# A change to a kernel

A Trainium2 kernel in raw Bass. Each change is traced through the code before it is run; then its result is given, and at the end why.

## The inputs

From the reference program:

~~~python
D_MODEL = 1024
BATCH = 1
SEQ = 256
DEPTH = 4
DEC_BATCH = 8
DEC_SEQ = 8
PAST_LEN = 2048
PAGE_SIZE = 128
F32 = jnp.float32
N_MIXERS = 3
N_A = (DEPTH + 2) // N_MIXERS
N_B = (DEPTH + 1) // N_MIXERS
N_C = DEPTH // N_MIXERS
EXPAND = 2
BRANCH = EXPAND * D_MODEL
CONV_W = 4
EPS = 1e-6
LRU_WIDTH = BRANCH
LRU_BLOCKS = 8
LRU_BLOCK = LRU_WIDTH // LRU_BLOCKS
LRU_C = 8.0
SSD_HEAD_DIM = 64
SSD_HEADS = BRANCH // SSD_HEAD_DIM
SSD_STATE = 128
SSD_GROUPS = 8
SSD_CONV_DIM = BRANCH + 2 * SSD_GROUPS * SSD_STATE
SSD_CHUNK = 128
HGRN_KEY_DIM = 128
HGRN_HEADS = BRANCH // HGRN_KEY_DIM
HGRN_VAL_DIM = BRANCH // HGRN_HEADS
HGRN_CHUNK = 16
N_MEM = 256
X_HEADS = 4
X_HEAD_DIM = D_MODEL // X_HEADS
kernel_name = 'hybrid_rglru_ssd_hgrn2_memxattn_step'
~~~

The reference program's inputs, by name, type and shape:

~~~text
x_prompt: float32 [1, 256, 1024]
x_sample: float32 [8, 8, 1024]
mem_prompt: float32 [1, 256, 1024]
state_rglru_conv: float32 [2, 8, 3, 2048]
state_rglru_h: float32 [2, 8, 2048]
state_ssd_conv: float32 [1, 8, 3, 4096]
state_ssd: float32 [1, 8, 32, 64, 128]
state_hgrn: float32 [1, 8, 16, 128, 128]
cache_mem_k: float32 [4, 8, 256, 4, 256]
cache_mem_v: float32 [4, 8, 256, 4, 256]
norm_g: float32 [4, 4, 1024]
mem_norm_g: float32 [4, 1024]
rg_w_in: float32 [2, 1024, 4096]
rg_conv_w: float32 [2, 4, 2048]
rg_conv_b: float32 [2, 2048]
rg_w_a: float32 [2, 8, 256, 256]
rg_b_a: float32 [2, 2048]
rg_w_x: float32 [2, 8, 256, 256]
rg_b_x: float32 [2, 2048]
rg_lambda: float32 [2, 2048]
rg_w_out: float32 [2, 2048, 1024]
ssd_w_in: float32 [1, 1024, 6176]
ssd_conv_w: float32 [1, 4, 4096]
ssd_conv_b: float32 [1, 4096]
ssd_dt_bias: float32 [1, 32]
ssd_a_log: float32 [1, 32]
ssd_d: float32 [1, 32]
ssd_norm_g: float32 [1, 2048]
ssd_w_out: float32 [1, 2048, 1024]
hg_w_in: float32 [1, 1024, 8192]
hg_lower_bounds: float32 [4, 2048]
hg_norm_g: float32 [1, 2048]
hg_w_out: float32 [1, 2048, 1024]
x_w_q: float32 [4, 1024, 1024]
x_w_k: float32 [4, 1024, 1024]
x_w_v: float32 [4, 1024, 1024]
x_w_o: float32 [4, 1024, 1024]
~~~

## The kernel

This version passes the check below. Parts that the changes do not touch are left out, as marked.

~~~python
from contextlib import ExitStack
import concourse.bass as bass
from concourse import mybir
F32 = mybir.dt.float32
F32R = mybir.dt.float32r
ALU = mybir.AluOpType
ACT = mybir.ActivationFunctionType
AX = mybir.AxisListType.X
P = 128
D = 1024
KD = D // P
BR = 2 * D
SEQ = 256
NB = 8
NL = 8
NS = NB * NL
NT = SEQ + NS
DEPTH = 4
NMEM = 256
# ... lines 20 to 23 left out
EXT = SEQ + 3 + NB * SEG
CV = EXT - 3
SC = SEQ + 3
SLOTS = 4
HALVES = 4
# ... lines 29 to 68 left out
    def did(self, ins):
        ins.then_inc(self.sem, 1)
        self.count.n += 1
# ... lines 72 to 75 left out
def trunk(nc, A, RES):
    with ExitStack() as ctx:
        def sb(name, shape, dt=F32):
            return ctx.enter_context(nc.sbuf_tensor(name, shape, dt))
        sems = {}
        shared = {"lam_abs": ("par_read", 1, 2), "lb_diff": ("par_read", 1, 3), "sd_sel": ("par_read", 1, 4),
                  "sd_dt_abs": ("par_read", 1, 5), "sd_dta": ("par_read", 1, 6),
                  "lb_exp": ("lam_exp", 1, 1), "sd_dth_read": ("lam_exp", 1, 2), "sd_dt_exp": ("lam_exp", 1, 3),
                  "sd_a": ("lam_exp", 1, 4), "sd_sums_read": ("lam_exp", 1, 5),
                  "sd_dth_full": ("pro_full", 1, 14), "sd_dt_full": ("pro_full", 1, 15), "sd_sums_full": ("pro_full", 1, 16), "yt_full": ("pro_full", 1, 17),
# ... lines 86 to 99 left out
        def past(name, n):
            _, scale, base = shared.get(name, (name, 1, 0))
            if scale > 1:
                n = n * scale
            return S(name), (n + base if base else n)
        def S(name):
            name = shared.get(name, (name,))[0]
            if name not in sems:
                sems[name] = ctx.enter_context(nc.semaphore(name))
            return sems[name]
        X = sb("X", [P, KD, NT])
        with ExitStack() as layout:
            Hh, Hl = (layout.enter_context(nc.sbuf_tensor(name, [P, KD, NT], F32R)) for name in ("Hh", "Hl"))
        cache_area = sb("cache_area", [P, 2 * KD * NT])
        memn = sb("memn", [P, KD, NMEM])
# ... lines 115 to 117 left out
        wh = sb("wh", [P, HALVES, 8, P], F32R)
        ident, ones, upper = sb("ident", [P, P]), sb("ones", [P, P]), sb("upper", [P, P])
# ... lines 120 to 124 left out
        par = sb("par", [P, 6, P])
        smallc = sb("smallc", [P, 512])
# ... lines 127 to 130 left out
        with ExitStack() as layout:
            def lay(name, shape, dt=F32):
                return layout.enter_context(nc.sbuf_tensor(name, shape, dt))
# ... lines 134 to 141 left out
        with ExitStack() as layout:
            layout.enter_context(nc.sbuf_tensor("hg_below", [P, HG_PARTS], F32))
# ... lines 144 to 146 left out
        ps = ctx.enter_context(nc.psum_tensor("ps", [P, 8, 512], F32))
# ... lines 148 to 164 left out
        eps_c, tiny_c, zero_c = smallc[:, 0:1], smallc[:, 1:2], smallc[:, 2:3]
        lb, oml = smallc[:, 176:192], smallc[:, 192:208]
        dcol = smallc[:, 208:224]
        rgc = smallc[:, 16:176].rearrange("p (c l t) -> p c l t", c=5, l=2)
        dtb, alog = smallc[:, 224:256], smallc[:, 256:288]
        landed = [S(f"w_landed{s}") for s in range(SLOTS)]
        hi_ready, lo_ready, used = S("w_hi_ready"), S("w_lo_ready"), S("w_used")
# ... lines 172 to 205 left out
            return pairs if n < 7 else last_rows
        def gates_of(wa, wx, g):
            def f(dst, q):
                h, k = q // 2, q % 2
# ... lines 210 to 215 stand in the diff
        hg_A, hg_eA = sb("hg_A", [P, 4, 9])[:], sb("hg_eA", [P, 4, 9])[:]
        hg_eg, hg_en = sb("hg_eg", [P, 2, 8])[:], sb("hg_en", [P, 2, 8])[:]
        hg_eA = [hg_eA, smallc[:, 208:244].rearrange("p (r a) -> p r a", r=4)]
        hg_eg = [hg_eg, smallc[:, 352:368].rearrange("p (h b) -> p h b", h=2)]
# ... lines 220 to 224 left out
        w_rg = lambda l: A["rg_w_in"][l]
        w_ssd, w_hg = A["ssd_w_in"][0], A["hg_w_in"][0]
        block = ctx.enter_context(nc.Block())
        c = carver(2 * KD * NT)
        x_rows, mem_rows, par_rows = c(3, D), c(2, D), c(6, P)
# ... lines 230 to 236 left out
        rg_so, rg_hist, rg_fix = c(2, P), c(2, P), c(2, NB)
# ... lines 238 to 252 left out
        sd_dth, sd_sel = sd_yo2[:, 0, :], smallc[:, 448:480]
# ... lines 254 to 260 left out
        hg_kt, hg_kx = c(2, P), par[:, 3, :]
# ... lines 262 to 264 left out
        hg_s1 = [c(P), smallc[:, 384:512]]
# ... lines 266 to 285 left out
        at_m = smallc[:, 288:352].rearrange("p (a b) -> p a b", b=8)
# ... lines 287 to 293 left out
        def _(sp):
            blocks = Count()
            def put(load):
                m = blocks.n
                slot = m % SLOTS
                if m >= SLOTS:
                    sp.wait_ge(used, blocks.at() * 2 - 2 * (SLOTS - 1))
                for q in (1, 2, 3, 0):
# ... lines 302 to 318 stand in the diff
                cols = bass.ds(i * 256, 256)
                sp.wait_ge(*past("rg_so_ready", 8 * l + i + 1))
                flat = rg_so.rearrange("p t c -> p (t c)")
# ... lines 322 to 328 left out
            def rg(l):
                wa, wx, w, wo = A["rg_w_a"][l], A["rg_w_x"][l], w_rg(l), A["rg_w_out"][l]
                def hist(i):
                    cols = bass.ds(i * 256, 256)
                    if i:
                        sp.wait_ge(*past("rg_ht_full", 8 * l + i))
                    flat = rg_hist.rearrange("p t c -> p (t c)")
                    sp.dma_start(flat[0:24, :], A["state_rglru_conv"][l].rearrange("b k c -> (b k) c")[:, cols]).then_inc(S("rg_hist_in"), 16)
                    sp.dma_start(flat[24:32, :], A["state_rglru_h"][l][:, cols]).then_inc(S("rg_hist_in"), 16)
# ... lines 338 to 346 left out
                sp.wait_ge(*past("h_ready", KD * (1 if l == 0 else 7)))
                if l == 0:
                    sp.wait_ge(*past("pro_full", 14))
                hist(0)
                put(gates_of(wa, wx, 0))
# ... lines 352 to 359 stand in the diff
                        u(i + 1)
                    else:
                        put(out_of(wo, 0))
# ... lines 363 to 368 stand in the diff
                    put(out_of(wo, n))
                    if n == 2:
                        rg_store(l, 5)
# ... lines 372 to 375 left out
            def ssd():
                st = A["state_ssd"][0].rearrange("b (g t h) p n -> g t (h p) b n", t=2, h=2)
# ... lines 378 to 398 left out
                def hist(i):
# ... lines 400 to 402 left out
                    for c0, n, at in ((BR + i * P, P, 0), (BR + 1024 + i * P, P, P), (i * 256, 256, 256)):
                        sp.dma_start(flat[0:24, at:at + n], A["state_ssd_conv"][0].rearrange("b k c -> (b k) c")[:, c0:c0 + n]).then_inc(S("sd_hist_in"), 16)
                def out(p, b):
                    put(part_of(A["ssd_w_out"][0], 512 * p, 512 * b))
                for i in range(GROUPS):
# ... lines 408 to 413 left out
                    if i == 0:
                        sp.wait_ge(*past("h_ready", 3 * KD))
# ... lines 416 to 438 left out
            def hg():
                st = A["state_hgrn"][0].rearrange("b (g t) k v -> g t k b v", t=2)
                so = RES["hs_s"][0].rearrange("b (g t) k v -> g t k b v", t=2)
                sq = RES["hs_p"][0, 0].rearrange("(g t) k v -> g k t v", t=2)
                w = A["hg_w_out"][0]
# ... lines 444 to 460 left out
                sp.wait_ge(*past("h_ready", 5 * KD))
# ... lines 462 to 481 left out
            def attention(layer, stores=None):
                def cache(n):
                    b, half = n % 16 // 2, n % 2
                    src = A["cache_mem_k" if n < 16 else "cache_mem_v"][layer, b, half * P:(half + 1) * P].rearrange("m h d -> m (h d)")
# ... lines 486 to 488 left out
                for h in range(XH):
                    put(cols_of(A["x_w_k"][layer], h * 256))
# ... lines 491 to 499 left out
                def values(layer, h0=0):
                    for h in range(h0, XH):
                        put(cols_of(A["x_w_v"][layer], h * 256))
                def query(h):
                    put(cols_of(A["x_w_q"][layer], h * 256))
                if layer == 0:
                    values(0)
# ... lines 507 to 526 left out
                sp.wait_ge(*past("h_ready", KD * (2 * layer + 2)))
# ... lines 528 to 535 left out
                if not last:
                    put(cols_of(A["x_w_v"][layer + 1], 0))
                for h in range(4 if last else 3):
                    put(cols_of(A["x_w_o"][layer], h * 256))
                for n in range(CACHED, 32):
                    cache(n)
                if not last:
                    put(cols_of(A["x_w_o"][layer], 768))
                    values(layer + 1, 1)
# ... lines 545 to 550 left out
            sp.dma_start(RES["y_p"][0].rearrange("(a p) d -> p a d", p=P), x_rows[:, 0:2, :]).then_inc(S("out_y"), 16)
            sp.dma_start(RES["y_s"].rearrange("b l d -> (b l) d"), x_rows[64:128, 2, :]).then_inc(S("out_y"), 16)
# ... lines 553 to 561 left out
        def _(pe):
            units = Count()
            fresh = []
            def halves(n=1):
                pe.wait_ge(hi_ready, parted(units.at(n)))
                pe.wait_ge(lo_ready, parted(units.at(n)))
            def done(mm, n=1):
                mm.then_inc(used, n)
                units.n += n
            def high(half, j):
                assert units.n % 2 == half
                return wh[:, parted(units.n) % HALVES, j]
            def low(half, j):
                assert units.n % 2 == half
                return wl[:, units.n // 2 % SLOTS, j, half * P:(half + 1) * P]
            def pair():
                n = parted(units.n) % HALVES
                return lambda k: wh[:, n:n + 2, k, :]
# ... lines 580 to 582 left out
            def three(out, wi, mh, ml, start, stop):
                pe.matmul(out, high(*wi), mh, start=start, stop=False)
                pe.matmul(out, high(*wi), ml, start=False, stop=False)
                return pe.matmul(out, low(*wi), mh, start=False, stop=stop)
            def project(bank, half, mh=Hh, ml=Hl, n=NT):
                pe.wait_ge(hi_ready, parted(units.at(1)))
                for k in range(8):
                    if fresh:
                        pe.wait_ge(*past("h_ready", fresh[0] + k + 1))
                    pe.matmul(ps[:, bank, 0:n], high(half, k), mh[:, k, 0:n], start=(k == 0), stop=False)
                    pe.matmul(ps[:, bank, 0:n], high(half, k), ml[:, k, 0:n], start=False, stop=False)
                fresh.clear()
                pe.wait_ge(lo_ready, parted(units.at(1)))
                for k in range(8):
                    mm = pe.matmul(ps[:, bank, 0:n], low(half, k), mh[:, k, 0:n], start=False, stop=(k == 7))
                done(mm)
            def sum_square(n, bank, k, width=NT):
                pe.wait_ge(*past("sq_ready", n * KD + k + 1))
                mm = pe.matmul(ps[:, bank, 0:width], ones[:], SQ[:, k, 0:width], start=(k == 0), stop=(k == KD - 1))
                if k == KD - 1:
                    mm.then_inc(S("ssq_full"), 1)
            def sum_squares(n, bank, width=NT):
                for k in range(KD):
                    sum_square(n, bank, k, width)
            def sum_added(n, bank, upto, rest=()):
                pe.wait_ge(*past("sq_added", upto))
                mm = pe.matmul(ps[:, bank, 0:NT], ones[:], SQ[:, 0], start=True, stop=not rest)
                for k in rest:
                    pe.wait_ge(*past("sq_ready", n * KD + k + 1))
# ... lines 612 to 635 stand in the diff
                def take_u(i):
                    if g0 + i:
                        pe.wait_ge(*past("rg_u_in", g0 + i))
                        pe.wait_ge(*past("rg_ht_read", g0 + i))
                    project(0, 0)
                    pe.wait_ge(*past("rg_hist_in", 32 * (g0 + i + 1)))
                    project(1, 1)
                    for t in range(2):
                        mm = pe.transpose(ps[:, 1, 320 + 32 * t:352 + 32 * t], rg_hist[0:32, t, :], ident[0:32, 0:32])
                    mm.then_inc(S("rg_ht_full"), 1)
                def take_gate(i):
                    if g0 + i:
                        pe.wait_ge(*past("rg_gate_read", g0 + i))
                    project(2, 0)
                    project(3, 1)
                def turn_pack(i, bank):
                    pe.wait_ge(*past("rg_pack_ready", g0 + i + 1))
                    for t in range(2):
                        mm = pe.transpose(ps[0:36, bank, t * P:(t + 1) * P], rg_pack[i % 2][:, t, :], ident[:])
                    mm.then_inc(S("rg_so_full"), 1)
                def take_ri(i):
# ... lines 657 to 665 left out
                    for m in range(2):
# ... lines 667 to 670 left out
                        done(mm)
                def take_out(n):
# ... lines 673 to 679 left out
                    done(mm)
                def take_last(half):
                    halves()
                    pe.wait_ge(*past("rg_o_ready", g0 + GROUPS))
                    for t in range(4):
                        for k in range(2):
                            mm = three(ps[:, 4 * half + t, 0:NT], (half, 2 * t + k), Oh16[:, 14 + k, :], Ol16[:, 14 + k, :], False, k == 1)
# ... lines 687 to 697 stand in the diff
                take_ri(0)
                for i in range(1, GROUPS):
                    take_gate(i)
                    if i >= 2:
                        pe.wait_ge(*past("rg_ri_read", g0 + i))
                        turn_pack(i - 2, 4)
                    if i < GROUPS - 1:
                        take_u(i + 1)
# ... lines 706 to 723 left out
            def ssd():
                fresh.append(2 * KD)
# ... lines 726 to 749 left out
                def take_bc(i, half):
# ... lines 751 to 761 left out
                    for t in range(4):
                        mm = pe.transpose(ps[:, 1, 320 + 24 * t:344 + 24 * t], sd_hist[0:24, t, :], ident[0:24, 0:24])
# ... lines 764 to 780 left out
                def turn(j):
# ... lines 782 to 788 left out
                    for T in range(2):
                        for t in range(2):
                            mm = pe.transpose(ps[:, 4, (2 * T + t) * P:(2 * T + t + 1) * P], sd_f[:, 2 + t, T * P:(T + 1) * P], ident[:])
                    mm.then_inc(S("sd_xt_full"), 1)
                    for t in range(3):
                        mm = pe.transpose(ps[:, 5, t * P:(t + 1) * P], sd_f[:, (2, 3, 0)[t], NT - P:NT], ident[:])
                    mm.then_inc(S("sd_xs_full"), 1)
                    for T in range(2):
                        mm = pe.transpose(ps[:, 6, T * P:(T + 1) * P], sd_f[:, 0, T * P:(T + 1) * P], ident[:])
# ... lines 798 to 800 left out
                    pe.matmul(ps[64:P, 7, 256:320], sd_f[:, 0, SEQ:NT], sd_f[:, 1, SEQ:NT], start=True, stop=True).then_inc(S("sd_cb_full"), 1)
                def decays(j):
                    def dta(T, h, n, rows=slice(0, P)):
                        return sd_ta[rows, 1, T, 4 * j + h:4 * j + h + 1].broadcast_to([rows.stop - rows.start, n])
# ... lines 805 to 814 left out
                def turn_states(j):
                    for n, reads in enumerate((("sd_seg0_ready",), (), ("sd_seg1_ready", "sd_eo1_read"), ("sd_seg2_ready", "sd_eo2_read"))):
# ... lines 817 to 820 left out
                        for b in range(4):
                            mm = pe.transpose(ps[:, ST_BANK[n], b * P:(b + 1) * P], sd_s0[:, n // 2, 4 * (n % 2) + b, :], ident[:])
# ... lines 823 to 832 left out
                def turn_pack(j):
                    pe.wait_ge(*past("sd_in_read", j + 1))
                    for t in range(4):
                        mm = pe.transpose(ps[0:27, 2, t * P:(t + 1) * P], sd_pack[:, t, :], ident[:])
                    mm.then_inc(S("sd_so_full"), 1)
                def from_states(j):
                    pe.wait_ge(*past("sd_st3_read", j + 1))
                    rows_of_c = sd_f[:, 1:3, :].rearrange("p t s -> p (t s)")
                    for b in range(NB):
                        g, c = b % 4, SEQ + NL * b
# ... lines 843 to 845 left out
                def outputs(j, t):
# ... lines 847 to 858 left out
                    own = ident[:].rearrange("p (g r) -> p g r", g=4)[:, :, 0:NL]
# ... lines 860 to 876 left out
                def take_out(p, half, bank, added):
# ... lines 878 to 885 left out
                    done(mm)
# ... lines 887 to 948 left out
            def hg():
# ... lines 950 to 977 left out
                def turn_and_score(i, h):
# ... lines 979 to 989 left out
                    pe.transpose(ps[0:64, 5, 256:384], hg_k[:, h, SEQ:NT], ident[:]).then_inc(S("hg_kt_full"), 1)
# ... lines 991 to 1002 left out
                def turn_back(i, h):
# ... lines 1004 to 1013 left out
                    pe.matmul(ps[0:64, 4, 256:320], hg_ks[:, h, :], hg_q[i % 2][:, h, SEQ:NT], start=True, stop=True).then_inc(S("hg_att_full"), 1)
# ... lines 1015 to 1017 left out
                def gain(i, h, half):
                    if half == 0:
                        pe.wait_ge(*past("hg_vm_ready", i * 2 + (h + 1)))
                    if i + h + half:
                        pe.wait_ge(*past("hg_sn_read", i * 4 + (2 * h + half)))
                    if half == 0:
                        pe.wait_ge(*past("hg_kp_ready", i * 2 + (h + 1)))
                    v = hg_vm[:, 4 * half:4 * half + 4, :]
                    pe.matmul(ps[:, 7, :], hg_kp[:, 0, :], v, start=True, stop=False)
                    pe.matmul(ps[:, 7, :], hg_kp[:, 1, :], v, start=False, stop=True).then_inc(S("hg_sn_full"), 1)
# ... lines 1028 to 1141 left out
            def attention(L):
# ... lines 1143 to 1159 left out
                def values(bank, a):
# ... lines 1161 to 1165 left out
                    if a:
                        done(mm, 2)
                def turn_memory(h):
# ... lines 1169 to 1171 left out
                    for c in range(2):
                        t = 2 * h + c
                        for a in range(2):
                            mm = pe.transpose(ps[:, 4 + h % 2, 256 * a + P * c:256 * a + P * (c + 1)], at_kt[:, t, a * P:(a + 1) * P], ident[:])
# ... lines 1176 to 1184 left out
                if L == 0:
                    for p in range(XH):
                        pe.wait_ge(*past("at_kvt_ready", KD * L + p + 5))
                        values(p, 0)
                        values(p, 1)
                        if p == 0:
                            turn_memory(3)
                fresh.append(KD * (2 * L + 1))
# ... lines 1193 to 1207 left out
                def turn_cache(n):
                    kb = cached(n)
                    for g in range(2):
                        if n:
                            pe.wait_ge(*past(f"at_kbt{g}_ready", seen + n))
                        for j in range(4):
                            c = 4 * g + j
                            mm = pe.transpose(ps[:, 4 + g, j * P:(j + 1) * P], kb[:, c * P:(c + 1) * P], ident[:])
# ... lines 1216 to 1232 left out
                def prompt_turn(T, g):
# ... lines 1234 to 1236 left out
                    for h in range(2):
                        for a in range(2):
                            mm = pe.transpose(ps[:, 6, (2 * h + a) * P:(2 * h + a + 1) * P], at_pp[:, 2 * g + h, a * P:(a + 1) * P], ident[:])
# ... lines 1240 to 1258 left out
                if L < DEPTH - 1:
                    pe.wait_ge(*past("at_kbt1_ready", seen + 16))
                    pe.wait_ge(*past("mem_normal", 2 * KD * (L + 1)))
                    values(5, 0)
                pe.wait_ge(*past("at_p_ready", L + 1))
                for a in range(2):
                    for hb in range(2):
                        mm = pe.transpose(ps[:, 6, a * 256 + hb * P:a * 256 + (hb + 1) * P], at_p[:, hb, a * P:(a + 1) * P], ident[:])
                mm.then_inc(S("at_pt_full"), 1)
                if L < DEPTH - 1:
                    values(5, 1)
# ... lines 1270 to 1272 left out
                def turn_so(hb):
                    pe.wait_ge(*past("at_so_ready", 2 * L + hb + 1))
                    for c in range(2):
                        mm = pe.transpose(ps[:, 6 + hb, P * c:P * (c + 1)], at_so[:, hb, c * P:(c + 1) * P], ident[:])
# ... lines 1277 to 1298 left out
                values(4, 0)
                sum_added(4 + 4 * L, 6, 3 * L + 3, (KD - 1,))
                values(4, 1)
                values(5, 0)
                values(5, 1)
                sum_squares(5 + 4 * L, 7)
                pe.wait_ge(*past("at_v_ready", XH * (L + 1) + 2))
                values(4, 0)
                values(4, 1)
# ... lines 1308 to 1315 left out
            for k in range(KD):
                pe.wait_ge(*past("x_ready", 2 * DEPTH * KD + k + 1))
                for a in range(3):
                    t0 = (0, P, NT - P)[a]
                    mm = pe.transpose(ps[:, k, a * P:(a + 1) * P], X[:, k, t0:t0 + P], ident[:])
                mm.then_inc(S("yt_full"), 1)
        @block.gpsimd
        def _(pool):
# ... lines 1324 to 1328 left out
            steps.did(pool.memset(ident[:], 1.0))
# ... lines 1330 to 1333 left out
            mask(ident[:], [[-1, P]], 0, 1, ALU.is_equal)
            pool.memset(smallc[:, 3:4], 0.0).then_inc(S("consts"), 1)
# ... lines 1336 to 1354 left out
            v = restart[:, 0:SEQ].rearrange("p (c t) -> p c t", t=16)
            steps.did(pool.memset(v[:, :, 0:1], 0.0))
            v = restart[:, SEQ:NT].rearrange("p (c t) -> p c t", t=8)
            steps.did(pool.memset(v[:, :, 0:1], 0.0))
            steps.sync()
            pool.memset(smallc[:, 3:4], 0.0).then_inc(S("consts"), 1)
            def low(n):
                slot, half = n // 2 % SLOTS, n % 2
                pool.wait_ge(hi_ready, parted(n + 1))
                for r in range(0, 8, 2):
                    src = raw[:, slot, r:r + 2, half * P:(half + 1) * P]
# ... lines 1366 to 1371 stand in the diff
        def _(act):
            steps = Chain(act, S("act_steps"))
            nx = Count()
            stage_end = [ATT_AT[0]]
            def split():
# ... lines 1377 to 1381 left out
                act.activation(wh[:, nx.n % HALVES], raw[:, slot, :, half * P:(half + 1) * P], ACT.Copy).then_inc(hi_ready, 1)
                nx.n += 1
            def upto(n, most=HALVES - 2):
                while nx.n < min(parted(n) + most, parted(stage_end[0])):
                    split()
            def ahead(n):
                upto(n, HALVES)
# ... lines 1389 to 1393 left out
            def square(src, wait, width=NT):
                sq_width[0], sq_src[0] = width, src
                squares(0, wait)
            def root(n, bank, width=NT):
                act.wait_ge(*past("ssq_full", n + 1))
                act.wait_ge(*past("rs_used", n)) if n else None
                steps.did(act.activation(rs[:, 0:width], ps[:, bank, 0:width], ACT.Ln, bias=eps_c, scale=1.0 / D))
                steps.sync()
                act.activation(rs[:, 0:width], rs[:, 0:width], ACT.Exp, scale=-0.5).then_inc(S("rs_ready"), 1)
            def high(n):
                out = Oh if n % 2 else Hh
                for k in range(KD):
                    act.wait_ge(*past("h_full", KD * n + k + 1))
                    act.activation(out[:, k, :], Y[:, k], ACT.Copy).then_inc(S("h_high"), 1)
            for name, how, tile, r0 in rows:
                src = A[name].rearrange(how, c=P)
# ... lines 1410 to 1423 stand in the diff
                    act.wait_ge(*past("rg_ht_full", g0 + i + 1))
                    if g0 + i >= 2:
                        act.wait_ge(*past("rg_in_read", g0 + i - 1))
                    own = rg_in[i % 2]
                    steps.did(act.activation(own[:, :, 3:SC], ps[:, 0:2, 0:SEQ], ACT.Copy))
                    act.activation(samples(own, SC)[:, :, :, 3:SEG], ps[:, 0:2, SEQ:NT].rearrange("p t (b s) -> p t b s", b=NB), ACT.Copy).then_inc(S("rg_u_in"), 1)
# ... lines 1430 to 1466 left out
                if l == 0:
                    square(memn, lambda k: act.wait_ge(*past("mem_ready", k + 1)), NMEM)
                enter(0)
                if l == 0:
                    root(1, 7, NMEM)
# ... lines 1472 to 1500 left out
            def ssd():
                def rows_of_steps():
                    act.wait_ge(*past("sd_dth_full", 1))
                    act.activation(sd_dth, ps[:, 4, 0:NT], ACT.Copy).then_inc(S("sd_dth_read"), 1)
                def steps_of_time():
                    act.wait_ge(*past("sd_dt_abs", 1))
                    act.activation(sd_tw[:, 1], sd_tw[:, 1], ACT.Exp, scale=-1.0).then_inc(S("sd_dt_exp"), 1)
                    act.wait_ge(*past("in_head", 64))
                    act.activation(alog, alog, ACT.Exp).then_inc(S("sd_a"), 1)
                def sums_of_steps():
                    act.wait_ge(*past("sd_sums_full", 1))
                    w = sd_ta.rearrange("p c t h -> p c (t h)")
                    steps.did(act.activation(w[:, 2, 0:64], ps[:, 5, 0:64], ACT.Copy))
                    steps.did(act.activation(w[64:P, 2, 64:96], ps[64:P, 5, 64:96], ACT.Copy))
# ... lines 1515 to 1517 left out
                def take_in(i):
# ... lines 1519 to 1521 left out
                    steps.did(act.activation(sd_in[:, :, 3:SC], ps[:, 0:4, 0:SEQ], ACT.Copy))
                    act.activation(samples(sd_in, SC)[:, :, :, 3:SEG], ps[:, 0:4, SEQ:NT].rearrange("p t (b s) -> p t b s", b=NB), ACT.Copy).then_inc(S("sd_in_ready"), 1)
# ... lines 1524 to 1526 left out
                def sigmoids(i):
# ... lines 1528 to 1530 left out
                    steps.did(act.activation(sd_sig[:, :, 0:SEQ], sd_c[:, :, 0:SEQ], ACT.Sigmoid))
                    act.activation(sd_sig[:, :, SEQ:NT].rearrange("p t (b s) -> p t b s", b=NB), samples(sd_c, SC)[:, :, :, 0:NL], ACT.Sigmoid).then_inc(S("sd_sig_ready"), 1)
# ... lines 1533 to 1732 left out
            def attention(L):
# ... lines 1734 to 1741 left out
                def x_squares(n):
                    for k in range(KD):
                        act.wait_ge(*past("x_ready", KD * (n + 1) + k + 1))
                        if k == 0:
                            act.wait_ge(*past("ssq_full", 3 + 2 * n))
                        act.activation(SQ[:, k, :], X[:, k], ACT.Square).then_inc(S("sq_ready"), 1)
# ... lines 1748 to 1751 left out
                root(2 + 4 * L, 6)
# ... lines 1753 to 1756 left out
                root(3 + 4 * L, 7)
                take(4)
                if L:
                    upto(Q_AT[L])
                high(2 * L + 1)
# ... lines 1762 to 1764 left out
                for t in range(KD):
                    upto(Q_AT[L] + t + 2)
# ... lines 1767 to 1792 left out
                act.activation(Oh.rearrange("p (b c) n -> p b c n", c=2)[:, :, :, 0:SEQ], ps[:, 0:4, :].rearrange("p b (c m) -> p b c m", c=2),
# ... lines 1794 to 1799 left out
                for hb in range(2):
# ... lines 1801 to 1803 left out
                    c0 = SEQ + 32 * hb
                    act.activation(Oh.rearrange("p (h c) n -> p c h n", c=2)[:, :, :, c0:c0 + 32],
                                   ps[:, 6 + hb, 0:256].rearrange("p (c h q) -> p c h q", c=2, h=XH), ACT.Copy).then_inc(S("at_o_high"), 1)
                for t in range(KD):
                    upto(O_AT[L] + t + 2)
# ... lines 1809 to 1813 left out
                root(4 + 4 * L, 6)
# ... lines 1815 to 1818 left out
                root(5 + 4 * L, 7)
                keep_values(2)
                high(2 * L + 2)
                stage_end[0] = ATT_AT[L + 1]
                upto(MIX_AT[L + 1])
# ... lines 1824 to 1834 left out
        def _(dve):
# ... lines 1836 to 1840 left out
            def copy(out, src):
                return ts(out, src, 1.0, None, MUL)
            def apart(v):
                return samples(v, SC)[:, :, :, 0:NL]
            def by_seq(v):
                return v[:, :, SEQ:NT].rearrange("p t (b s) -> p t b s", b=NB)
# ... lines 1847 to 1864 left out
            def normal(n, root, src, g):
                wait("rs_ready", root + 1)
                for k in range(KD):
                    stt(Y[:, k], src[:, k], g(k), rs[:], MUL, MUL).then_inc(S("h_full"), 1)
                wait("h_full", KD * n + KD)
                dve.sem_inc(S("rs_used"), 1)
                h, l = (Oh, Ol) if n % 2 else (Hh, Hl)
                for k in range(KD):
                    wait("h_high", KD * n + k + 1)
                    tt(l[:, k, :], Y[:, k], h[:, k, :].bitcast(F32), SUB).then_inc(S("h_ready"), 1)
            def residual(root, g):
                wait("rs_ready", root + 1)
                for k in range(KD + 1):
                    if k < KD:
                        did(stt(Y[:, k], Y[:, k], g(k), rs[:], MUL, MUL))
                    if k > 0:
                        dve.wait_ge(steps.sem, steps.count.at(-1 if k < KD else 0))
                        tt(X[:, k - 1], X[:, k - 1], Y[:, k - 1], ADD).then_inc(S("x_ready"), 1)
                dve.sem_inc(S("rs_used"), 1)
            def add_squares(n, tiles=KD):
                for k in range(1, tiles):
# ... lines 1886 to 1889 left out
                    if k < tiles - 1:
                        did(ins)
                    else:
# ... lines 1893 to 1905 stand in the diff
            stt(lam_e, lam, -1.0, lam, MUL, MAX).then_inc(S("lam_abs"), 1)
            v = par[:, 4, 64:128].rearrange("p (l t) -> p l t", l=4)
            e = lb_e.rearrange("p (l t) -> p l t", l=4)
            did(tt(lb, v[:, 0], v[:, 1], MAX))
            sync()
            did(tt(lb, lb, v[:, 2], MAX))
            sync()
            did(tt(lb, lb, v[:, 3], MAX))
# ... lines 1914 to 1923 stand in the diff
            did(ts(c3, lam, -1.0, 0.0, MUL, MAX))
            sync()
            did(tt(c4, c4, c3, ADD))
            sync()
# ... lines 1928 to 1937 stand in the diff
                    did(tt(memn[:, k], memn[:, k], rs[:, 0:NMEM], MUL))
                sync()
                dve.sem_inc(S("rs_used"), 1)
# ... lines 1941 to 1951 left out
            def memory_norm(L, tiles=range(KD)):
                for k in tiles:
                    ts(memh[:, k], memn[:, k], par[:, 5, L * 8 + k:L * 8 + k + 1], None, MUL).then_inc(S("mem_normal"), 1)
            def rg(l):
                g0 = 8 * l
                def outs(i):
# ... lines 1958 to 1961 left out
                    copy(rg_so[0:36], ps[0:36, bank, 0:256].rearrange("p (t c) -> p t c", t=2)).then_inc(S("rg_so_ready"), 1)
                def conv(i):
                    own, u, pack = rg_in[i % 2], rg_u[i % 2], rg_pack[i % 2]
                    tap = lambda k, j: par[:, 1, l * 64 + k * 16 + 2 * i + j:l * 64 + k * 16 + 2 * i + j + 1]
                    wait("rg_ht_full", g0 + i + 1)
                    wait("rg_u_in", g0 + i + 1)
                    ht = ps[:, 1, 320:384].rearrange("p (t c) -> p t c", t=2)
                    did(copy(samples(own, SC)[:, :, :, 0:3], ht[:, :, 0:24].rearrange("p t (b k) -> p t b k", b=NB)))
                    copy(rg_h0[i % 2], ht[:, :, 24:32]).then_inc(S("rg_ht_read"), 1)
# ... lines 1971 to 1978 left out
                    for j in range(2):
                        did(stt(u[:, j, 0:SEQ], own[:, j, 3:SC], tap(3, j), rg_w[:, j, 0:SEQ], MUL, ADD))
                        ins = stt(u[:, j, SEQ:NT].rearrange("p (b s) -> p b s", b=NB), samples(own, SC)[:, j, :, 3:SEG], tap(3, j), samples(rg_w, SC)[:, j, :, 0:NL], MUL, ADD)
# ... lines 1982 to 1987 left out
                    did(copy(pack[:, :, 0:3], own[:, :, SEQ:SEQ + 3]))
                    copy(pack[:, :, 3:27].rearrange("p t (b k) -> p t b k", b=NB), samples(own, SC)[:, :, :, NL:SEG]).then_inc(S("rg_in_read"), 1)
# ... lines 1990 to 1997 left out
                def scan(i):
# ... lines 1999 to 2011 left out
                    did(copy(pack[:, :, 27:28], rg_r[:, :, SEQ - 1:SEQ]))
                    copy(pack[:, :, 28:36], by_seq(rg_r)[:, :, :, NL - 1]).then_inc(S("rg_pack_ready"), 1)
# ... lines 2014 to 2023 left out
                wait("h_ready", KD * (1 if l == 0 else 7))
# ... lines 2025 to 2048 left out
            def ssd():
                sm = slice(64, P)
                heads = lambda v, T: v.rearrange("p (t h c) -> p t h c", t=T, h=4)
                wide = lambda v, n: v.unsqueeze(len(v.shape)).broadcast_to(list(v.shape) + [n])
                wait("h_ready", 3 * KD)
# ... lines 2054 to 2056 left out
                did(tt(sd_sel, ident[:, 0:32], ident[:, 32:64], ADD))
                for r in (64, 96):
                    sync()
                    ins = tt(sd_sel, sd_sel, ident[:, r:r + 32], ADD)
                    if r == 64:
                        did(ins)
                    else:
# ... lines 2064 to 2070 stand in the diff
                    stt(sd_tw[:, 1], sd_tw[:, 0], -1.0, sd_tw[:, 0], MUL, MAX).then_inc(S("sd_dt_abs"), 1)
                    wait("sd_dt_exp", 1)
                    did(ts(sd_tw[:, 0], sd_tw[:, 0], 0.0, None, MAX))
                    log1p(sd_tw[:, 1], sd_tw[:, 2], sd_tw[:, 3], sd_tw[:, 4])
# ... lines 2075 to 2077 left out
                    stt(sd_ta[:, 1], sd_ta[:, 0], -1.0, alog.unsqueeze(1).broadcast_to([P, 3, 32]), MUL, MUL).then_inc(S("sd_dta"), 1)
                def history(i):
# ... lines 2080 to 2083 left out
                    copy(samples(sd_in, SC)[:, :, :, 0:3], ht).then_inc(S("sd_ht_read"), 1)
                def conv(i):
                    cols = (16 + i, 24 + i, 2 * i, 2 * i + 1)
                    tap = lambda k, t: par[:, 3, 32 * k + cols[t]:32 * k + cols[t] + 1]
# ... lines 2088 to 2091 left out
                    for t in range(4):
                        did(ts(sd_c[:, t, 0:CV], sd_in[:, t, 0:CV], tap(0, t), par[:, 4, cols[t]:cols[t] + 1], MUL, ADD))
# ... lines 2094 to 2101 left out
                def pack(i):
                    if i:
                        wait("sd_so_full", i)
                    did(copy(sd_pack[:, :, 0:3], sd_in[:, :, SEQ:SEQ + 3]))
                    copy(sd_pack[:, :, 3:27].rearrange("p t (b k) -> p t b k", b=NB), samples(sd_in, SC)[:, :, :, NL:SEG]).then_inc(S("sd_in_read"), 1)
                def last_rows(j):
# ... lines 2108 to 2110 left out
                    copy(sd_so[0:27], ps[0:27, 2, :].rearrange("p (t c) -> p t c", t=4)).then_inc(S("sd_so_ready"), 1)
# ... lines 2112 to 2114 left out
                def activate(i):
                    wait("sd_sig_ready", i + 1)
                    did(tt(sd_f[:, :, 0:SEQ], sd_sig[:, :, 0:SEQ], sd_c[:, :, 0:SEQ], MUL))
# ... lines 2118 to 2120 left out
                def turned(j):
# ... lines 2122 to 2125 left out
                    did(copy(sd_bt[sm, 2, :], ps[sm, 5, 256:384]))
                    tt(sd_bm[sm], ps[sm, 5, 256:384].unsqueeze(1).broadcast_to([64, NB, P]), wide(s_block[sm, :], P), MUL).then_inc(S("sd_xs_read"), 1)
                    wait("sd_cb_full", j + 1)
                    did(tt(sd_cb[:, 0:2], ps[:, 7, 0:256].rearrange("p (t c) -> p t c", t=2), upper[:].unsqueeze(1).broadcast_to([P, 2, P]), MUL))
                    tt(sd_cb[sm, 2, 0:64], ps[sm, 7, 256:320], s_causal[sm], MUL).then_inc(S("sd_cb_read"), 1)
                def decays(j):
# ... lines 2132 to 2153 left out
                    for T in range(2):
                        wait(f"sd_exp{T}", j + 1)
                        did(tt(sd_e[:, T], sd_e[:, T], sd_cb[:, T].unsqueeze(1).broadcast_to([P, 4, P]), MUL))
                    wait("sd_exp2", j + 1)
                    tt(sd_e[sm, 2, :, 0:64], sd_e[sm, 2, :, 0:64], sd_cb[sm, 2, 0:64].unsqueeze(1).broadcast_to([64, 4, 64]), MUL).then_inc(S("sd_m_ready"), 1)
# ... lines 2159 to 2167 left out
                def outputs(j, t):
# ... lines 2169 to 2174 left out
                    stt(sd_y[:, t, :], sd_f[:, 2 + t, :], dcol[:, 2 * j + t:2 * j + t + 1], ps[:, 5 + t, 0:NT], MUL, ADD).then_inc(S(f"sd_y{t}_read"), 1)
# ... lines 2176 to 2185 left out
                def finish(j):
                    wait("sd_rs_ready", j + 1)
                    wait("sd_yz_ready", j * 2 + 2)
                    for t in range(2):
                        ins = stt(sd_y[:, t, :], sd_y[:, t, :], par[:, 4, 32 + 2 * j + t:33 + 2 * j + t], sd_rs, MUL, MUL)
# ... lines 2191 to 2252 left out
            def hg():
                sm = slice(64, P)
                wide = lambda v, n: v.unsqueeze(len(v.shape)).broadcast_to(list(v.shape) + [n])
                r16 = restart[:, SEQ:SEQ + 16]
                wait("h_ready", 5 * KD)
                did(dve.memset(hg_A[:, :, 0:1], 0.0))
                did(dve.memset(hg_sq[:, :, 192:256], 0.0))
                def turned(i, h):
# ... lines 2261 to 2264 left out
                    did(copy(hg_kx, ps[:, 5, 256:384]))
                    copy(hg_kt, ps[:, 5, 0:256].rearrange("p (t c) -> p t c", t=2)).then_inc(S("hg_kt_read"), 1)
                    sync()
                    did(copy(hg_kp[:, 0, :], hg_kx))
# ... lines 2269 to 2271 left out
                    did(tt(hg_att[h][:, 0:SEQ].rearrange("p (t c) -> p t c", t=2), ps[:, 4, 0:SEQ].rearrange("p (t c) -> p t c", t=2),
                           upper[:].unsqueeze(1).broadcast_to([P, 2, P]), MUL))
                    tt(hg_att[h][0:64, SEQ:NT], ps[0:64, 4, SEQ:NT], s_causal[0:64], MUL).then_inc(S("hg_att_ready"), 1)
# ... lines 2275 to 2291 left out
                def blocks_of_v(i, h):
# ... lines 2293 to 2298 left out
                    tt(hg_vm[:], hg_v[:, 2, h * P:(h + 1) * P].unsqueeze(1).broadcast_to([P, NB, P]), wide(s_block[:], P), MUL).then_inc(S("hg_vm_ready"), 1)
# ... lines 2300 to 2319 left out
                def sums_of_logs(i):
# ... lines 2321 to 2342 left out
                    tt(hg_D, hg_D, dmask[:].unsqueeze(1).broadcast_to([P, 4, 72]), MUL).then_inc(S("hg_G_ready"), 1)
# ... lines 2344 to 2409 left out
            def attention(L):
# ... lines 2411 to 2420 left out
                def take_keys(h):
# ... lines 2422 to 2424 left out
                    copy(at_k[:, h % 2], two_halves(4 + h % 2)).then_inc(S("at_k_ready"), 1)
# ... lines 2426 to 2429 left out
                if L == 0:
                    for p in range(XH):
                        dve.wait_ge(used, ATT_AT[L] + KD + 2 * p + 2)
                        copy(at_v[:, :, 256 * p:256 * p + 256], two_halves(p)).then_inc(S("at_v_ready"), 1)
                wait("h_ready", KD * (2 * L + 2))
# ... lines 2435 to 2463 left out
                def prompt_turned(T, g):
                    wait("at_ppt_full", 4 * L + 2 * T + g + 1)
                    copy(at_ppt[:, 2 * g:2 * g + 2, :, T * P:(T + 1) * P], ps[:, 6, :].rearrange("p (h a m) -> p h a m", h=2, a=2)).then_inc(S("at_ppt_read"), 1)
                prompt_max(0)
                for n in range(16):
# ... lines 2469 to 2471 left out
                    copy(at_kbt[:, n % 2, 4:8, :], ps[:, 5, :].rearrange("p (c m) -> p c m", c=4)).then_inc(S("at_kbt1_ready"), 1)
# ... lines 2473 to 2563 left out
~~~

## The check

Each version is built for the chip and then run in the instruction-level simulator with its race detector on. The run must end, and the outputs must be finite and agree with the reference within bounds. A version can fail by a data race, a semaphore race, a deadlock, NaN or inf, wrong values, a read of memory that it has not written, or a refusal by the build. The simulator fills memory that was never written with NaN and refuses most reads of bytes that still belong to an earlier tile. The race detector takes semaphore waits and drains, with what follows from them, as order. Queue order serves between TensorE's matmuls and transposes, except in the row-tile case below; on another engine it does not order a compute instruction's write after an earlier compute instruction's read, whatever the distance. It also counts as data races, when nothing orders them, two engines on one PSUM bank and 32-partition quadrant, reads included; two matmuls from different row tiles of one tiling mode into one bank and quadrant; and two Pool instructions in which different Q7 cores both read or both write the same 16 partitions, the cores being counted from each operand's start partition. A wait on an engine's compute instruction covers its earlier compute instructions. Most reads of SBUF or PSUM bytes last written under another tensor's name are refused, padding included.

## Change 1, to the kernel above

~~~diff
--- before.py
+++ after.py
@@ -210,6 +210,8 @@
                 src = (wa, wx)[h].rearrange("g i (j c) -> (g i) j c", c=P)[bass.ds(g * 256 + k * P, P)]
                 return dst[:, 2 * k:2 * k + 2, h * P:(h + 1) * P], src
             return f
+        X_BANK = (0, 1, 2, 4, 5, 6, 7, 0)
+        d_row = smallc[:, 480:512]
         lam_e, lb_e, tmp32 = smallc[:, 352:384], smallc[:, 384:448], smallc[:, 448:512]
         hg_gt = gate_area[:, 1280:1360].rearrange("p (h n) -> p h n", h=2)
         hg_B = smallc[:, 244:276].rearrange("p (r a) -> p r a", r=4)
@@ -302,17 +304,13 @@
                     dst, src = load(raw[:, slot], q)
                     sp.dma_start(dst, src).then_inc(landed[slot], 16)
                 blocks.n += 1
+            sp.dma_start(x_rows[0:64, 2, :], A["x_sample"].rearrange("b l d -> (b l) d")).then_inc(S("in_x"), 16)
             sp.dma_start(x_rows[:, 0:2, :], A["x_prompt"][0].rearrange("(a p) d -> p a d", p=P)).then_inc(S("in_x"), 16)
-            sp.dma_start(x_rows[64:128, 2, :], A["x_sample"].rearrange("b l d -> (b l) d")).then_inc(S("in_x"), 16)
-            sp.dma_start(x_rows[0:64, 2, :], A["x_sample"].rearrange("b l d -> (b l) d")).then_inc(S("in_x"), 16)
             def memory_rows():
                 for j in range(2):
                     sp.dma_start(mem_rows[:, j, :], A["mem_prompt"][0, j * P:(j + 1) * P, :]).then_inc(S("in_mem"), 16)
             def per_head():
-                with nc.allow_non_contiguous_dma(reason="32 values, spread over the partitions"):
-                    d = A["ssd_d"].rearrange("l (t h) -> l h t", h=2)
-                    for h in range(2):
-                        sp.dma_start(dcol[64 * h:64 * h + 64, :], d[0:1, h, :].broadcast_to([64, 16])).then_inc(S("in_head"), 16)
+                sp.dma_start(d_row, A["ssd_d"][0:1, :].broadcast_to([P, 32])).then_inc(S("in_head"), 16)
                 sp.dma_start(dtb, A["ssd_dt_bias"][0:1, :].broadcast_to([P, 32])).then_inc(S("in_head"), 16)
                 sp.dma_start(alog, A["ssd_a_log"][0:1, :].broadcast_to([P, 32])).then_inc(S("in_head"), 16)
             def rg_store(l, i):
@@ -352,8 +350,6 @@
                 if l:
                     store_values(3)
                 hist(1)
-                if l == 0:
-                    per_head()
                 for i in range(1, GROUPS):
                     gate(i)
                     if i < GROUPS - 1:
@@ -363,6 +359,8 @@
                     put(gates_of(wa, wx, i))
                     if i < GROUPS - 1:
                         hist(i + 1)
+                    if l == 0 and i == 1:
+                        per_head()
                     if i >= 3:
                         rg_store(l, i - 3)
                 for n in range(1, 8):
@@ -612,24 +610,28 @@
                     mm = pe.matmul(ps[:, bank, 0:NT], ones[:], SQ[:, k], start=False, stop=(k == KD - 1))
                 mm.then_inc(S("ssq_full"), 1)
             pe.wait_ge(*past("consts", 1))
+            pe.wait_ge(*past("in_x", 32))
+            for k in range(KD):
+                if k == 7:
+                    pe.wait_ge(*past("x_ready", 1))
+                for a in range(2):
+                    pe.transpose(ps[:, X_BANK[k], a * P:(a + 1) * P], x_rows[:, a, k * P:(k + 1) * P], ident[:])
+                mm = pe.transpose(ps[:, X_BANK[k], SEQ:NT], x_rows[0:64, 2, k * P:(k + 1) * P], ident[0:64, 0:64])
+                mm.then_inc(S("pro_full"), 1)
+                if k >= 2:
+                    sum_square(0, 3, k - 2)
             pe.wait_ge(*past("in_par", 16 * 12))
             for n, tiles in enumerate(([par_rows[:, t, :] for t in range(4)], [par_rows[:, 4, :], par_rows[0:32, 5, :]])):
                 for j, tile in enumerate(tiles):
                     r = tile.shape[0]
-                    mm = pe.transpose(ps[:, n, j * P:j * P + r], tile, ident[0:r, 0:r])
+                    mm = pe.transpose(ps[:, 1 + n, j * P:j * P + r], tile, ident[0:r, 0:r])
                 mm.then_inc(S("pro_full"), 1)
-            pe.wait_ge(*past("in_x", 48))
-            for k in range(KD):
-                if k >= 6:
-                    pe.wait_ge(*past("par_read", k - 5))
-                for a in range(3):
-                    mm = pe.transpose(ps[:, (2 + k) % 8, a * P:(a + 1) * P], x_rows[:, a, k * P:(k + 1) * P], ident[:])
-                mm.then_inc(S("pro_full"), 1)
-            sum_squares(0, 2)
+            sum_square(0, 3, 6)
+            sum_square(0, 3, 7)
             pe.wait_ge(*past("in_mem", 32))
             for k in range(0, KD, 2):
                 for a in range(4):
-                    mm = pe.transpose(ps[:, 3 + k // 2, a * P:(a + 1) * P], mem_rows[:, a % 2, (k + a // 2) * P:(k + a // 2 + 1) * P], ident[:])
+                    mm = pe.transpose(ps[:, 4 + k // 2, a * P:(a + 1) * P], mem_rows[:, a % 2, (k + a // 2) * P:(k + a // 2 + 1) * P], ident[:])
                 mm.then_inc(S("pro_full"), 1)
             def rg(l):
                 g0 = 8 * l
@@ -687,11 +689,37 @@
                         if t < 3:
                             mm.then_inc(S("rg_out"), 1)
                     done(mm)
-                fresh.append(KD * (0 if l == 0 else 6))
-                take_u(0)
+                def first_products(m):
+                    pe.wait_ge(hi_ready, m + 2)
+                    for k in range(KD):
+                        pe.wait_ge(*past("h_high", k + 1))
+                        for n in (m, m + 1):
+                            pe.matmul(ps[:, n, 0:NT], wh[:, n, k], Hh[:, k, :], start=(k == 0), stop=False)
+                    for k in range(KD):
+                        pe.wait_ge(*past("h_ready", k + 1))
+                        for n in (m, m + 1):
+                            pe.matmul(ps[:, n, 0:NT], wh[:, n, k], Hl[:, k, :], start=False, stop=False)
+                def last_product(m):
+                    pe.wait_ge(lo_ready, m + 1)
+                    for k in range(KD):
+                        mm = pe.matmul(ps[:, m, 0:NT], low(m % 2, k), Hh[:, k, :], start=False, stop=(k == KD - 1))
+                    done(mm)
                 if l == 0:
+                    first_products(0)
+                    first_products(2)
+                    last_product(0)
+                    last_product(1)
+                    pe.wait_ge(*past("rg_hist_in", 32))
+                    for t in range(2):
+                        mm = pe.transpose(ps[:, 1, 320 + 32 * t:352 + 32 * t], rg_hist[0:32, t, :], ident[0:32, 0:32])
+                    mm.then_inc(S("rg_ht_full"), 1)
                     sum_squares(1, 7, NMEM)
-                take_gate(0)
+                    last_product(2)
+                    last_product(3)
+                else:
+                    fresh.append(KD * 6)
+                    take_u(0)
+                    take_gate(0)
                 take_u(1)
                 if l == 0:
                     pe.wait_ge(*past("rs_ready", 2))
@@ -1366,6 +1394,7 @@
                     out = wl[:, slot, r:r + 2, half * P:(half + 1) * P]
                     ins = pool.tensor_tensor(out, src, wh[:, parted(n) % HALVES, r:r + 2].bitcast(F32), ALU.subtract)
                 ins.then_inc(lo_ready, 1)
+            pool.wait_ge(*past("h_ready", KD))
             for n in PARTED:
                 low(n)
         @block.scalar
@@ -1410,14 +1439,15 @@
                 act.dma_start(par_rows[r0:r0 + src.shape[0], tile, :], src).then_inc(S("in_par"), 16)
             act.preload_act_table_set(EXP_SET)
             act.wait_ge(*past("consts", 1))
+            square(X, lambda k: act.wait_ge(*past("x_ready", k + 1)))
+            root(0, 3)
+            upto(0)
+            high(0)
+            upto(2)
             act.wait_ge(*past("lam_abs", 1))
             act.activation(lam_e, lam_e, ACT.Exp, scale=-1.0).then_inc(S("lam_exp"), 1)
             act.wait_ge(*past("lb_diff", 1))
             act.activation(lb_e, lb_e, ACT.Exp).then_inc(S("lb_exp"), 1)
-            square(X, lambda k: act.wait_ge(*past("x_ready", k + 1)))
-            root(0, 2)
-            upto(2)
-            high(0)
             def rg(l):
                 g0, base = 8 * l, MIX_AT[3 * l]
                 def enter(i):
@@ -1893,13 +1923,17 @@
                         ins.then_inc(S("sq_added"), 1)
             def gain(L, j):
                 return lambda k: par[:, 0, (L * 4 + j) * 8 + k:(L * 4 + j) * 8 + k + 1]
-            wait("pro_full", 1)
-            copy(par[:, 0:4, :], ps[:, 0, :].rearrange("p (a n) -> p a n", a=4)).then_inc(S("par_read"), 1)
-            wait("pro_full", 2)
-            did(copy(par[:, 4, :], ps[:, 1, 0:P]))
-            copy(par[:, 5, 0:32], ps[:, 1, P:P + 32]).then_inc(S("par_read"), 1)
+            for k in range(KD):
+                wait("pro_full", 1 + k)
+                copy(X[:, k], ps[:, X_BANK[k], 0:NT]).then_inc(S("x_ready"), 1)
+            wait("pro_full", 9)
+            copy(par[:, 0:4, :], ps[:, 1, :].rearrange("p (a n) -> p a n", a=4)).then_inc(S("par_read"), 1)
+            wait("pro_full", 10)
+            did(copy(par[:, 4, :], ps[:, 2, 0:P]))
+            copy(par[:, 5, 0:32], ps[:, 2, P:P + 32]).then_inc(S("par_read"), 1)
             sync()
             wait("par_read", 2)
+            normal(0, 0, X, gain(0, 0))
             for j in range(3):
                 did(copy(rgc[:, j], par[:, 2, 32 * j:32 * j + 32].rearrange("p (l t) -> p l t", l=2)))
             lam = par[:, 2, 96:128]
@@ -1914,10 +1948,8 @@
             sync()
             tt(e, v, lb.unsqueeze(1).broadcast_to([P, 4, 16]), SUB).then_inc(S("lb_diff"), 1)
             for k in range(KD):
-                bank = (2 + k) % 8
-                wait("pro_full", 3 + k)
-                did(copy(X[:, k, 0:SEQ], ps[:, bank, 0:SEQ]))
-                copy(X[:, k, SEQ:NT], ps[:, bank, 320:384]).then_inc(S("x_ready"), 1)
+                wait("pro_full", 11 + k // 2)
+                copy(memn[:, k], ps[:, 4 + k // 2, 256 * (k % 2):256 * (k % 2) + 256]).then_inc(S("mem_ready"), 1)
             wait("lam_exp", 1)
             c3, c4 = (rgc[:, j].rearrange("p l t -> p (l t)") for j in (3, 4))
             log1p(lam_e, tmp32[:, 0:32], tmp32[:, 32:64], c4)
@@ -1928,10 +1960,6 @@
             did(ts(c3, c4, -8.0, None, MUL))
             sync()
             did(ts(c4, c3, -1.0, None, MUL))
-            normal(0, 0, X, gain(0, 0))
-            for k in range(KD):
-                wait("pro_full", 11 + k // 2)
-                copy(memn[:, k], ps[:, 3 + k // 2, 256 * (k % 2):256 * (k % 2) + 256]).then_inc(S("mem_ready"), 1)
             def memory_scale():
                 wait("rs_ready", 2)
                 for k in range(KD):
@@ -2064,7 +2092,9 @@
                         ins.then_inc(S("sd_sel"), 1)
                 def time_steps():
                     wait("sd_dt_full", 1)
-                    wait("in_head", 64)
+                    wait("in_head", 48)
+                    for h in range(2):
+                        did(copy(dcol[64 * h:64 * h + 64, :], d_row[64 * h:64 * h + 64].rearrange("p (t h) -> p h t", h=2)[:, h]))
                     three_ = lambda v: v.rearrange("p (t h) -> p t h", t=3)
                     did(tt(three_(sd_tw[:, 0]), three_(ps[:, 4, NT:NT + 96]), dtb.unsqueeze(1).broadcast_to([P, 3, 32]), ADD))
                     sync()
~~~

### Trace

1. Hunks in order.
   - New names X_BANK and d_row = smallc[:, 480:512].
   - SP: x_sample is loaded once, into rows 0:64, so in_x totals 32. per_head makes one d load instead of two, so in_head changes.
   - SP: per_head moves from after hist(1) to after hist(2).
   - PE prologue: X transposes come first, into X_BANK, with sums in bank 3. Parameters go to banks 1 and 2, memory rows to banks 4 to 7.
   - PE rg: first_products and last_product on banks 0 to 3 for l == 0.
   - Pool: a wait on h_ready KD before the first low.
   - ACT: squares, root(0, 3), upto(0), high(0), upto(2), then the lam and lb exponentials.
   - DVE: X copies first, then par, normal(0), and memn copies before log1p.
   - DVE time_steps: in_head 64 becomes 48, and two copies d_row → dcol are added.

2. Does x_rows hold what the transposes read? The DMAs fill rows 0:64 of plane 2 and all rows of planes 0 and 1. PE waits `in_x` 32, which is both DMAs at 16 each. It reads `x_rows[0:64, 2, ...]` with `ident[0:64, 0:64]`, giving 64 columns at SEQ:NT = 256:320. DVE copies `ps[:, X_BANK[k], 0:NT]`, all of it written. Rows 64:128 of plane 2 are no longer read there.

3. Are X banks reused too soon? Trips k = 0 to 6 use banks 0, 1, 2, 4, 5, 6, 7. Trip 7 reuses bank 0 after `x_ready` 1, the DVE read of bank 0. Trip k = 2 starts sum_square(0, 3, 0), which waits sq_ready 1. Trip 7 runs sum_square 5, waiting sq_ready 6; that square waited x_ready 6, so banks 0, 1, 2, 4, 5, 6 have been read by DVE. The parameter transposes in banks 1 and 2 therefore follow their reads. sum_square 7 waits sq_ready 8, hence x_ready 8, so bank 7 and the second use of bank 0 are read before memory rows reach banks 4 to 7. Closed.

4. pro_full count: 8 for X, 2 for parameters, 4 for memory, 14 in all. DVE waits 1..8, 9, 10, then 11 + k//2 up to 14. SP still waits 14 before hist(0). The counts agree.

5. Could the new first products meet a live reader?
   - Bank 0 was last read at x_ready 8, covered by sq_ready 8.
   - Bank 1 was read by the par copy. `h_high` 1 follows h_full 1, which DVE issues after waiting par_read 2.
   - Bank 2's reads end at the same par_read 2.
   - Bank 3 is read by ACT's root(0, 3). hi_ready 4 comes from ACT's later upto(2).
   - Bank 7 for sum_squares(1, 7) follows the memory squares, which wait mem_ready 8, the last copy from bank 7.

6. Do the startup waits form a cycle?
   - ACT's upto(0) splits halves 0 and 1 with most = 2, so hi_ready reaches 2. high(0) needs h_full from DVE's normal.
   - normal needs rs_ready 1 from root(0), which needs ssq_full 1. PE posts that after the parameter transposes.
   - DVE's h_ready needs only high(0). ACT then splits to 4, and Pool passes h_ready 8 and produces low halves.
   - lam_abs follows normal on DVE and is waited for by ACT after high(0). Memory copies precede DVE's lam_exp wait, so the memory squares can proceed.
   - last_product(0) waits lo_ready 1 and last_product(3) waits 4. Each done adds one to used, so units becomes 4, as with the old two calls.
   - The history transposes still post rg_ht_full 1 after rg_hist_in 32.

   No cycle is visible here.

7. Is d_row free when its DMA lands? tmp32 is smallc[:, 448:512], and the prologue's `log1p(lam_e, tmp32[:, 0:32], tmp32[:, 32:64], c4)` uses columns 480:512. per_head now follows hist(2), which waits rg_ht_full 2. PE's take_u(1) first waits rg_ht_read 1, a DVE increment from conv(0), after log1p. That closes the hazard. sd_sel is 448:480 and does not overlap. hg_s1 covers 384:512 but is used in the later mixer, after dcol has been copied.

8. Are the new dcol copies legal and right? Head pairs 2t and 2t + 1 are split by `rearrange("p (t h) -> p h t", h=2)[:, h]`. h = 0 goes to partitions 0:64 and h = 1 to 64:128, 16 columns each, matching the old two DMAs. Both operands are SBUF and start in one quadrant. The DMA covers all 128 partitions.

9. What does in_head reach now? per_head issues d_row, dtb and alog, each `.then_inc(S("in_head"), 16)`: 16, 32, 48. The old version issued two d loads, then dtb and alog: 64. The Trainium skill page "DMA: Bandwidth & Descriptors" says a completed DMA contributes its full 16 whatever its engine split, so three of them give 48 and no more. per_head is called once, under `l == 0 and i == 1`.

10. Who waits on it? DVE's time_steps was changed to `wait("in_head", 48)`. ACT's steps_of_time, outside every hunk, still reads `act.wait_ge(*past("in_head", 64))` before `act.activation(alog, alog, ACT.Exp).then_inc(S("sd_a"), 1)`. Is there another increment that could supply 16? None is printed. Part of the shared table is left out, so an alias cannot be excluded, but the old count of 64 equals exactly the four old loads.

11. Following that: ACT posts sd_dt_exp 1 and then stops at 64 with the semaphore at 48. sd_a is never posted and no later ACT work runs: no sd_in_ready, no sigmoids, no splits. DVE's next consumer of alog and PE's next halves wait for ever. SP then stops as well. The stall comes on every schedule, once the ssd mixer is reached.

12. Weighing: bank reuse, startup order and the d_row overlap all close by named waits, so nothing printed shows a race before the ssd mixer. The certain fault is the ACT wait for 64 against a total of 48. The forecast is a hang, with a small reserve for an alias in the unseen table.

Verdict before the run: it deadlocks (chance of passing: 4 in 100).

### Result

The version failed with a data race.

~~~text
PsumBankConflict: PSUM bank conflict (core 0): PE WRITE(ps) and the earlier DVE READ(ps) both use PSUM bank 7, partitions 0-31, and nothing orders them: the earlier instruction is DVE instruction #43 and engine PE is only synchronized with DVE instructions through #36.
Prior Instruction I-19963 : DVE TensorScalarPtr wait:S[pro_full]>=14 out=[dt.float32@memn_set+1792:[[2048, 128], [1, 256]]] in=[dt.float32@ps_set+3840:[[4096, 128], [1, 256]], 1] op0=AluOpType.mult reverse0=False op1=AluOpType.bypass reverse1=False apply_transpose=False is_tensor_scalar_addr=False is_scalar_tensor_tensor=False is_tensor_tensor_scan=False negate_second_output=False  update:S[mem_ready]++1
Current Instruction I-1896 :  PE Matmult wait:S[sq_ready]>=9 out=[dt.float32@ps_set+3584:[[4096, 128], [1, 256]]] in=[dt.float32@work_set+2560:[[16288, 128], [1, 256]], dt.float32@ones_set:[[128, 128], [1, 128]]] start_tensor_calc=True stop_tensor_calc=False tile_size=(128, 128) tile_position=(0, 0) 
~~~

## Trying a fix

The message's DVE read is the last memory copy: `memn` offset 1792 is 7 * 256, `ps` offset 3840 is bank 7 plus 256, and `pro_full` 14 is 11 + 7 // 2. The PE write at 3584 is the first matmul of `sum_squares(1, 7, NMEM)`: `sq_ready` 9 is 1 * 8 + 0 + 1. That square waited only for `mem_ready` 1, so PE is covered through DVE #36, not #43; step 5 wrongly credited it with `mem_ready` 8. The change moved memory rows from banks 3 to 6 onto 4 to 7. The repair must order all eight copies before the sum; a wait there leaves bank assignments alone. Separately, steps 9 to 11 show `in_head` ending at 48 while ACT awaits 64, so that stale count is mended too.

~~~diff
--- before.py
+++ after.py
@@ -714,4 +714,5 @@
                         mm = pe.transpose(ps[:, 1, 320 + 32 * t:352 + 32 * t], rg_hist[0:32, t, :], ident[0:32, 0:32])
                     mm.then_inc(S("rg_ht_full"), 1)
+                    pe.wait_ge(*past("mem_ready", KD))
                     sum_squares(1, 7, NMEM)
                     last_product(2)
@@ -1536,5 +1537,5 @@
                     act.wait_ge(*past("sd_dt_abs", 1))
                     act.activation(sd_tw[:, 1], sd_tw[:, 1], ACT.Exp, scale=-1.0).then_inc(S("sd_dt_exp"), 1)
-                    act.wait_ge(*past("in_head", 64))
+                    act.wait_ge(*past("in_head", 48))
                     act.activation(alog, alog, ACT.Exp).then_inc(S("sd_a"), 1)
                 def sums_of_steps():
~~~

`mem_ready` reaches 8 when the last bank 7 copy ends, and those copies need only `pro_full` 14 and work already passed by DVE, before its `lam_exp` wait. PE posts 14 earlier, so the new wait closes no cycle. ACT's 48 equals the three loads in `per_head`. The remaining risk lies in left-out lines: another user of `smallc[:, 480:512]`, or a bank reader that relied on the old startup order. Chance of passing: 81 in 100.

The patched version passed the check.

The run confirms both edits together; neither was tested alone, and the patched version was not run on a chip. The wait cures the race and gives up the overlap of the sum's first matmuls with the last memory copies. The try says the repair "must order all eight copies before the sum"; only those for k = 6 and 7 read bank 7. Letting the first memory square wait for `mem_ready` 8 would also do.

## Why change 1 failed

The rule is the check's: two engines on one PSUM bank and 32-partition quadrant need an order, reads included. In the passing kernel memory rows used banks 3 to 6 (`3 + k // 2`), so this sum met no memory copy in its bank.

A chip can give wrong results when the accesses overlap: the Trainium skill's PSUM page gives error 1004 and wrong read data for a TensorE write against a VectorE read. The matmul's columns 0:256 are also those that the k = 6 copy reads, and that copy too comes after DVE #36, so a write that lands before it spoils its data even with no overlap in time.

The trace in hindsight. Step 5 went wrong in its last bullet: "Bank 7 for sum_squares(1, 7) follows the memory squares, which wait mem_ready 8, the last copy from bank 7." The printed `sum_square` waits once per k, and `square(memn, lambda k: act.wait_ge(*past("mem_ready", k + 1)), NMEM)` waits once per k too. Running the first trip, as step 3 did for the X banks, would have shown it.

Step 12's claim that nothing printed shows a race before the ssd mixer falls with it, and so does the ranking: the race is met in PE's `rg` at l == 0, against a DVE copy of the prologue, well before the ssd mixer.

Steps 9 to 11 found a second fault, the ACT wait above the total of three loads. The patched version does not have it. The hang itself was not run.

To carry over. When a change moves PSUM reads into a bank that a later accumulation writes, test the wait before the first matmul, not the last: a per-tile wait for tile 0 does not cover another engine's reads of the later tiles.
